# A change to a kernel

A Trainium2 kernel in raw Bass. Each change is traced through the code before it is run; then its result is given, and at the end why.

## The inputs

From the reference program:

~~~python
D_MODEL = 1024
BATCH = 1
SEQ = 1024
DEPTH = 1
DEC_BATCH = 8
DEC_SEQ = 4
PAST_LEN = 4096
PAGE_SIZE = 128
EPS = 1e-6
N_MEM = 256
SSD_HEADS = 8
SSD_HEAD_DIM = 64
SSD_WIDTH = SSD_HEADS * SSD_HEAD_DIM
SSD_GROUPS = 2
SSD_STATE = 128
SSD_CONV = 4
SSD_CHUNK = 128
SSD_CONV_DIM = SSD_WIDTH + 2 * SSD_GROUPS * SSD_STATE
ATT_HEADS = 8
ATT_KV_HEADS = 2
ATT_GROUP = ATT_HEADS // ATT_KV_HEADS
ATT_HEAD_DIM = 64
ATT_WIDTH = ATT_HEADS * ATT_HEAD_DIM
ATT_KV_WIDTH = ATT_KV_HEADS * ATT_HEAD_DIM
WINDOW = 128
ATT_SCALE = ATT_HEAD_DIM ** -0.5
MIX_WIDTH = SSD_WIDTH + ATT_WIDTH
X_HEADS = 4
X_HEAD_DIM = D_MODEL // X_HEADS
X_SCALE = X_HEAD_DIM ** -0.5
D_FF = -(-8 * D_MODEL // (3 * 256)) * 256
IN_SPLITS = (SSD_WIDTH, SSD_CONV_DIM, SSD_HEADS, ATT_WIDTH, ATT_KV_WIDTH, ATT_KV_WIDTH)
IN_DIM = sum(IN_SPLITS)
SPLIT_AT = tuple(int(s) for s in np.cumsum(IN_SPLITS)[:-1])
kernel_name = 'hymba_ssd_swa_sink_memxattn_step'
~~~

The reference program's inputs, by name, type and shape:

~~~text
x_prompt: float32 [1, 1024, 1024]
x_sample: float32 [8, 4, 1024]
state_ssm: float32 [1, 8, 8, 64, 128]
state_conv: float32 [1, 8, 3, 1024]
cache_win_k: float32 [1, 8, 128, 2, 64]
cache_win_v: float32 [1, 8, 128, 2, 64]
cache_mem_k: float32 [1, 8, 256, 4, 256]
cache_mem_v: float32 [1, 8, 256, 4, 256]
mem_prompt: float32 [1, 256, 1024]
g_mix_pre: float32 [1, 1024]
w_in: float32 [1, 1024, 2312]
conv_w: float32 [1, 4, 1024]
conv_b: float32 [1, 1024]
dt_bias: float32 [1, 8]
a_log: float32 [1, 8]
d_skip: float32 [1, 8]
g_ssd_norm: float32 [1, 512]
sinks: float32 [1, 8]
w_out: float32 [1, 1024, 1024]
g_mix_post: float32 [1, 1024]
g_x_pre: float32 [1, 1024]
w_xq: float32 [1, 1024, 1024]
g_mem: float32 [1, 1024]
w_xk: float32 [1, 1024, 1024]
w_xv: float32 [1, 1024, 1024]
w_xo: float32 [1, 1024, 1024]
g_x_post: float32 [1, 1024]
g_ffn_pre: float32 [1, 1024]
w_gate: float32 [1, 1024, 2816]
w_up: float32 [1, 1024, 2816]
w_down: float32 [1, 2816, 1024]
g_ffn_post: float32 [1, 1024]
~~~

## The kernel

This version passes the check below. Parts that the changes do not touch are left out, as marked.

~~~python
from contextlib import ExitStack
import concourse.bass as bass
from concourse import mybir
F32 = mybir.dt.float32
F32R = mybir.dt.float32r
ALU = mybir.AluOpType
ACT = mybir.ActivationFunctionType
ds = bass.ds
P = 128
D = 1024
KT = D // P
SEQ = 1024
NCH = SEQ // P
NB, TS = 8, 4
# ... lines 15 to 19 left out
HD = 64
NST = 128
C_Z, C_XBC, C_DT, C_Q, C_K, C_V = 0, 512, 1536, 1544, 2056, 2184
# ... lines 23 to 29 left out
CREDIT = 32
# ... lines 31 to 36 left out
def ready(n):
    return n + 1 + CREDIT
# ... lines 39 to 42 left out
def build_mixers(nc, spent, io, mixT, residual, ident):
    ctx = ExitStack()
    with ctx:
        def sb(name, shape, dt=F32):
            return ctx.enter_context(nc.sbuf_tensor(name, shape, dt))
        def sem(name):
            spent.append(nc.alloc_semaphore(name=name))
            return spent[-1]
# ... lines 51 to 55 left out
        hn = [sb("a_hn0", [P, D]), sb("a_hn1", [P, D])]
# ... lines 57 to 128 left out
        bank = [ctx.enter_context(nc.psum_tensor(f"bank{n}", [P, 512], F32)) for n in range(8)]
        raw_full = [sem(f"raw_full{n}") for n in range(3)]
        x_full = [sem(f"x_full{n}") for n in range(3)]
        gpre_in, consts_in, consts_done, gmem_in, mem_stored = sem("gpre_in"), sem("consts_in"), sem("consts_done"), sem("gmem_in"), sem("mem_stored")
# ... lines 133 to 139 left out
        S = {n: sem(n) for n in names}
# ... lines 141 to 151 left out
        def credit(eng, who):
            for n in owners[who].split():
                eng.sem_inc(S[n], CREDIT)
# ... lines 155 to 166 left out
        def _(sp):
            sp.dma_start(xt(0), x_rows(0)).then_inc(x_full[0], 16)
            sp.dma_start(gpre[:], row("g_mix_pre").broadcast_to([P, D])).then_inc(gpre_in, 16)
            def load_x(t):
                if t < 9:
                    sp.wait_ge(S["hn_done"], ready(t - 3))
                else:
                    sp.wait_ge(S["hT_done"], ready(2 * (t - 2) + 1))
                    src = io["mem_prompt"][0, P * (t - 9):P * (t - 8), :]
                    sp.dma_start(hn[t % 2][:], src).then_inc(x_full[t % 3], 16)
# ... lines 177 to 179 left out
            def load_panel(n):
# ... lines 181 to 189 left out
                if T_Q <= k < T_K:
                    j = k - T_Q
                    cols = [(C_Q + HD * j, HD), (C_Q + HD * (j + 4), HD)]
# ... lines 193 to 205 left out
            for g in range(3):
                for n in range(NPA * g, NPA * g + NPA):
# ... lines 208 to 213 left out
                    if n == NPA * 2 + 4:
                        sp.wait_ge(S["hn_done"], ready(8))
                        sp.dma_start(gpre[:], row("g_mem").broadcast_to([P, D])).then_inc(gmem_in, 16)
# ... lines 217 to 220 left out
            for a, name, j0, j1 in ((0, "p_mem_k", 0, 8), (1, "p_mem_v", 0, 6), (1, "p_mem_v", 6, 8)):
                sp.wait_ge(S["evac_done"], ready(MEM0 + KT * a + j1 - 1))
                cols = slice(P * j0, P * j1)
# ... lines 224 to 306 left out
        def _(act):
# ... lines 308 to 332 left out
            def dt_part(g, step):
                cols = 24 if g < 2 else 16
                if step == 0:
                    act.wait_ge(S["dt_steps"], ready(6 * g + 1))
                    act.activation(de[:, 0:cols], dna[:, 0:cols], ACT.Exp).then_inc(S["dt_exp"], 1)
                elif step == 1:
                    act.wait_ge(S["dt_steps"], ready(6 * g + 2))
                    act.activation(dl[:, 0:cols], du[:, 0:cols], ACT.Ln).then_inc(S["dt_ln"], 1)
# ... lines 341 to 352 left out
            def gates(g, i):
                c, b, off = 3 * g + i, g % 2, 128 * i
                act.wait_ge(S["zs_done"], ready(c - 1))
                act.activation(tz[:], proj[:, b, T_Z:T_Z + 4, ds(off + 3, P)], ACT.Tanh, scale=0.5).then_inc(S["tanhz_done"], 1)
# ... lines 357 to 361 left out
            def queries(g, i):
                c, b, off = 3 * g + i, g % 2, 128 * i
                act.wait_ge(S["sc_done"], ready(2 * c - 1))
                act.activation(qs[:], proj[:, b, T_Q:T_Q + 4, ds(off + 3, P)], ACT.Copy, scale=0.125).then_inc(S["qs_done"], 1)
                act.wait_ge(S["k_shift"], ready(c))
                act.wait_ge(S["t1_done"], ready(c - 1))
                act.activation(kv[:, 1:3, :], proj[:, b, T_K:T_K + 2, ds(off + 3, P)], ACT.Copy).then_inc(S["kv_done"], 1)
# ... lines 369 to 513 left out
        def _(dve):
            credit(dve, "dve")
            dve.wait_ge(gpre_in, 16)
            def split_lo(n, s3, s2):
                dve.wait_ge(S["hi_done"], ready(n))
                dve.tensor_tensor(w_lo[:, s2], raw[:, s3], w_hi[:, s2].bitcast(F32), ALU.subtract).then_inc(S["lo_done"], 1)
            def norm(t):
# ... lines 521 to 526 left out
                dve.scalar_tensor_tensor(hn[t % 2][0:r, :], x_in(t)[0:r, :], rs[0:r, t:t + 1], gpre[0:r, :], ALU.mult, ALU.mult)\
                    .then_inc(S["hn_done"], 1)
            def norm_evac(t):
                r = group_rows(t)
                c0 = 128 * (t % 3)
                for h in range(2):
                    dve.wait_ge(S["hhi_done"], ready(2 * t + h))
                    dve.tensor_tensor(h_lo[:, 4 * h:4 * h + 4, c0:c0 + r],
                                      bank[2 + h][:, 0:4 * r].rearrange("p (k n) -> p k n", k=4),
                                      h_hi[:, 4 * h:4 * h + 4, c0:c0 + r].bitcast(F32), ALU.subtract).then_inc(S["hlo_done"], 1)
            def dt_part(d, step):
                rows, chunks = P, 3 if d < 2 else 2
                cols = 8 * chunks
# ... lines 540 to 590 left out
            def shift_keys(c):
                dve.wait_ge(S["sc_done"], ready(2 * c - 1))
# ... lines 593 to 622 left out
            def scores(g, i, r):
                c = 3 * g + i
                dve.wait_ge(S["sc_done"], ready(2 * c + r))
                dve.wait_ge(S["mask_done"], ready(c - 1))
                dve.wait_ge(S["pT_done"], ready(4 * c + 2 * r - 1))
                dve.sem_inc(S["scores_open"], 1)
# ... lines 629 to 779 left out
        def _(pe):
# ... lines 781 to 790 left out
            def norm(t):
                r = group_rows(t)
                cl = 3 * (t // 3) - 4
                pe.wait_ge(S["hn_done"], ready(t))
# ... lines 795 to 837 left out
            def scores(c, r):
# ... lines 839 to 842 left out
                mm_.then_inc(S["sc_done"], 1)
# ... lines 844 to 902 left out
            def mem_panel(n):
# ... lines 904 to 911 left out
                if t == 1:
                    mm_.then_inc(S["panel_done"], 1)
                    pe.wait_ge(S["panel_done"], ready(n - 1))
                    pe.sem_inc(S["panel_done"], 1)
# ... lines 916 to 982 left out
def mix_samples(nc, spent, io, mixT, ident, B):
    R = NS
    proj, bank, w = B["proj"], B["bank"], B
# ... lines 986 to 1047 left out
    spent += sems.values()
# ... lines 1049 to 1056 left out
    def sem(name):
        spent.append(nc.alloc_semaphore(name=name))
        return spent[-1]
    loaded, stored, state_full, state_stored = sem("s_loaded"), sem("s_stored"), [sem(f"s_sf{n}") for n in range(4)], [sem("s_ss0"), sem("s_ss1")]
    ctm_done, btm_done, stT_pe, stT_done, yoff_done, ch_done, sdec_done, snew_done = (
        sem(n) for n in "s_ctm s_btm s_stTpe s_stT s_yoff s_ch s_sdec s_snew".split())
# ... lines 1063 to 1065 left out
    def _(sp):
        for s in range(2):
            sp.sem_inc(state_stored[s], 16)
# ... lines 1069 to 1071 left out
        for name, cache in (("s_win_k", "cache_win_k"), ("s_win_v", "cache_win_v")):
            sp.dma_start(io[name][0, :, 0:P - TS], io[cache][0, :, TS:P]).then_inc(stored, 16)
# ... lines 1074 to 1089 left out
        for b in range(NB):
            sp.dma_start(io["s_conv"][0, b], halo[TS * b + 1:TS * b + TS, :]).then_inc(stored, 16)
# ... lines 1092 to 1099 left out
    def credit(eng, *which):
        for s in which:
            eng.sem_inc(s, CREDIT)
# ... lines 1103 to 1127 left out
        for hf in range(2):
# ... lines 1129 to 1199 left out
        for hf in range(2):
# ... lines 1201 to 1214 left out
    def _(dve):
# ... lines 1216 to 1264 left out
        with dve.Fori(0, NB // 4) as i:
            for r in range(4):
                s, n = r % 2, 4 * i + r
                dve.wait_ge(yoff_done, ready(n - 2))
                dve.tensor_tensor(ctm[:, s], xc[:, 6:8, :], bc(mrow[:, ds(n, 1), :], [P, 2, R]), ALU.mult).then_inc(ctm_done, 1)
                dve.wait_ge(ch_done, ready(n - 2))
                dve.tensor_tensor(btm[:, s], bt, bc(blk[:, ds(n, 1), 0:1], [R, 2, P]), ALU.mult).then_inc(btm_done, 1)
                dve.wait_ge(state_full[r], 16 * i + 16)
                dve.wait_ge(state_stored[s], 32 * i + 16 * (r // 2) + 16)
                dve.tensor_tensor(so[:, s], sn[r], bc(decs[:, :, ds(n, 1)], [P, 4, P]), ALU.mult).then_inc(sdec_done, 1)
# ... lines 1275 to 1292 left out
        for hf in range(2):
# ... lines 1294 to 1301 left out
            dve.tensor_tensor(sd[:, h2], nb_[:, h2], sinkr, ALU.subtract).then_inc(*step("dve", f"sd{hf}"))
# ... lines 1303 to 1309 left out
    def _(pe):
# ... lines 1311 to 1397 left out
        for hf in range(2):
# ... lines 1399 to 1421 left out
            for v in range(2):
                cols = slice(HD * v, HD * v + HD)
                pe.matmul(bank[7][:, cols], pn[:, hf, v, :], kvt[:, 0, cols], start=True, stop=False, skip_group_check=True)
                for b in range(4):
                    ins = pe.matmul(bank[7][R * b:R * b + R, cols], pt[:, v, R * b:R * b + R], cv[:, 4 * hf + b, cols],
# ... lines 1427 to 1429 left out
            pe.transpose(bank[4][:, 0:P], att, ident[:]).then_inc(*step("pe", f"aT{hf}"))
            pe.wait_ge(*after("act", f"mixa{hf}"))
# ... lines 1432 to 1439 stand in the diff
    n = 0
    for o in OPERANDS:
        if o == operand:
            return n + i
        n += PARTS[o[0]]
def walk(do):
    panels, post, prea, preb, split = do["panels"], do["post"], do["prea"], do["preb"], do["split"]
    sc, soft, pt, pv, mem = do["sc"], do["soft"], do["pt"], do["pv"], do["mem"]
    split(0)
    do["start"]()
    split(1)
# ... lines 1451 to 1531 left out
    panels("x2", 4, 4)
# ... lines 1533 to 1539 left out
    do["kt"](0, 1)
    pv(6)
    pt(7)
# ... lines 1543 to 1550 stand in the diff
            return ctx.enter_context(nc.sbuf_tensor("b_" + name, shape, dt))
        def sem(name):
            return keep.enter_context(nc.semaphore("b_" + name))
# ... lines 1554 to 1561 stand in the diff
        pm = sb("pm", [P, 2, 4, NMEM])
        pT = sb("pt", [P, 2, KT, P])
        hn = sb("hn", [P, D])
        junk = sb("junk", [P, D])
        gain = sb("gain", [P, 3, D])
        cache = sb("cache", [P, 2, D])
        tmp = sb("tmp", [P, D])
        mhalf = sb("mhalf", [P, 1])
        mstat = sb("stat", [P, 4, 2])
# ... lines 1571 to 1575 left out
        bank = [ctx.enter_context(nc.psum_tensor(f"b_bank{n}", [P, 512], F32)) for n in range(2)]
        pair = {n: ctx.enter_context(nc.psum_tensor(f"b_pair{n}", [P, 1024], F32)) for n in (2, 4, 6)}
        qpad = hn[:].rearrange("p (k i r) -> p k i r", k=KT, i=4)
        kT = (mkT[:], pm[:].rearrange("p s h n -> p (s h) n"))
        sp_ = pT[:, 1].rearrange("p k n -> p (k n)")[:, 0:NMEM]
# ... lines 1581 to 1590 stand in the diff
            dve="lo_done turn_free normed oplo_done hn_done nb_done p_done ptd_done natd_done memout_done scopyd_done slo_done",
            pool="ms_done rstd_done",
            pe="panel_done turn_done sc_done pT_done pv_done natT_done nv_done svT_done")
        S = {n: sem(n) for names in owners.values() for n in names.split()}
        nc.clear_and_free_semaphores(spent)
        scope = ExitStack()
        block = scope.enter_context(nc.Block())
        def credit(eng, who):
            for n in owners[who].split():
                eng.sem_inc(S[n], CREDIT)
        turn = {}
        number = lambda kind, i: turn.setdefault(f"{kind}{i}", len(turn))
        norms = {}
        nothing = dict.fromkeys("panels split sc soft pt pv fill kt ksc".split(), lambda *a: None)
        walk(dict(nothing, start=lambda: None, samples=lambda: None,
                  mem=number, preb=number,
                  post=lambda s, t: (number(s, t), norms.setdefault(("post", s, t), len(norms))),
                  prea=lambda s, t: norms.setdefault(("pre", s, t), len(norms))))
# ... lines 1609 to 1616 left out
        slot_of = lambda operand: OPERANDS.index(operand) % 2
# ... lines 1618 to 1625 left out
            return 4 * (m // 8) + m % 4
        def nat(m):
            return (cache[:], ot[0][:].rearrange("p k n -> p (k n)")[:, 0:2 * D].rearrange("p (m n) -> p m n", m=2), mv[:])[m % 3]
# ... lines 1629 to 1635 stand in the diff
            for i, name in ((0, "g_mix_post"), (1, "g_x_pre"), (2, "g_x_post")):
                sp.dma_start(gain[:, i], io[name].rearrange("(o n) -> o n", o=1).broadcast_to([P, D])).then_inc(gains_full, 16)
            def load_panel(n):
# ... lines 1639 to 1641 left out
                cols = io[name][:, P * j:P * j + P]
                if stage[0] != "w":
                    sp.dma_start(raw[:, n % 4], cols.rearrange("(k p) n -> p k n", p=P)).then_inc(raw_full[n % 4], 16)
                else:
                    sp.dma_start(raw[:, n % 4, 0:4], cols[0:SSD_W].rearrange("(k p) n -> p k n", p=P)).then_inc(raw_full[n % 4], 16)
# ... lines 1647 to 1650 left out
            def load_nat(m):
                name, b = nat_item(m)
                if m < 3:
                    sp.wait_ge(*((S["memout_done"], ready(1)), (S["turn_done"], ready(turn["o5"])),
# ... lines 1655 to 1662 left out
            for n in range(NPANELS):
                if n == 3:
                    for dst, name in ((cache, "p_mem_k"), (mv, "p_mem_v")):
                        sp.dma_start(dst[:], io[name][0, 0].rearrange("(m p) h d -> p m (h d)", p=P)).then_inc(mem_full, 16)
                for stage, g in (("w0", 0), ("w1", 1), ("w2", 2)):
                    if n == FIRST[stage] + (4 if g else 5):
                        sp.wait_ge(S["oplo_done"], ready(part_of(stage, 3)))
                        if g == 2:
                            sp.wait_ge(setup, 2)
# ... lines 1672 to 1677 stand in the diff
                    load_nat(1)
                if n == FIRST["o2"] + 6:
                    for m in range(2, 2 * NB):
# ... lines 1681 to 1683 left out
        def _(pool):
            credit(pool, "pool")
            pool.memset(mhalf[:], -0.5).then_inc(setup, 1)
            pool.wait_ge(setup, 1)
            def stat(n):
                s = n % 4
                pool.wait_ge(S["sq_done"], ready(n))
                pool.wait_ge(S["normed"], ready(n - 4))
                pool.tensor_scalar(mstat2[:, s], mstat[:, s, 0:1], 1.0 / D, EPS, ALU.mult, ALU.add).then_inc(S["ms_done"], 1)
                pool.wait_ge(S["ms_done"], ready(n))
                pool.tensor_tensor(mstat[:, s, 1:2], mstat2[:, s], mhalf[:], ALU.pow).then_inc(S["rstd_done"], 1)
            def split(g):
                if g == 2:
                    pool.wait_ge(S["oplo_done"], ready(part_of("w2", 3)))
                    pool.memset(xt(8), 0.0).then_inc(setup, 1)
            def sc(t):
                if t == 6:
                    pool.wait_ge(S["turn_done"], ready(turn["x8"]))
                    pool.memset(hn[:], 0.0).then_inc(setup, 1)
# ... lines 1703 to 1705 left out
        def x_ready(eng, n, t):
            before = [norms["post", s, u] for s, u in posts if u == t and norms["post", s, u] < n]
            if before:
                eng.wait_ge(S["normed"], ready(max(before)))
        @block.scalar
        def _(act):
# ... lines 1712 to 1716 left out
            def panels(stage, j0, cnt):
                for j in range(j0, j0 + cnt):
                    n = FIRST[stage] + j
                    w = width(stage)
                    dst = ot[OT_SLOT[stage]][:, j, 0:w]
                    act.wait_ge(S["panel_done"], ready(n))
                    act.activation(dst, bank[n % 2][:, 0:w], ACT.Copy).then_inc(S["evac_done"], 1)
                    if n + 2 < NPANELS:
                        hi(n + 2)
            def split(g):
                name = f"w{g}"
# ... lines 1728 to 1734 stand in the diff
                act.wait_ge(S["turn_done"], ready(u))
                act.wait_ge(S["normed"], ready(n - 4))
                act.wait_ge(S["sq_done"], ready(n - 1))
                act.activation(junk[:], pair[2][:], ACT.Square, accum_out=mstat[:, n % 4, 0:1]).then_inc(S["sq_done"], 1)
            def prea(s, t):
                n = norms["pre", s, t]
                x_ready(act, n, t)
                src = xt(t)
                act.wait_ge(S["normed"], ready(n - 4))
# ... lines 1744 to 1753 stand in the diff
                act.wait_ge(S["nb_done"], ready(t))
                act.wait_ge(S["pT_done"], ready(t - 2))
                for h in range(4):
                    ins = act.activation(pm[:, s, h], pair[4][:, NMEM * h:NMEM * h + NMEM], ACT.Exp, bias=nb[:, s, h:h + 1],
                                         scale=1.0 / 16, accum_out=rsum[:, s, h:h + 1])
                ins.then_inc(S["exp_done"], 1)
            def pt(t):
                act.wait_ge(S["pT_done"], ready(t))
                act.wait_ge(S["pv_done"], ready(t - 2))
                act.activation(pT[:, t % 2, 0:4], pair[6][:, 0:512].rearrange("p (k n) -> p k n", k=4), ACT.Copy).then_inc(S["pta_done"], 1)
            def pv(t):
# ... lines 1765 to 1771 stand in the diff
                act.wait_ge(S["evac_done"], ready(FIRST["x2"] + 7))
                if hf:
                    act.wait_ge(S["sc_done"], ready(11))
                for h in range(4):
                    ins = act.activation(qpad.rearrange("p (h e) i (g t) -> p h e i g t", e=2, t=TS)[:, h, :, :, h],
                                         ot[OT_SLOT["x2"]][:, 2 * h:2 * h + 2, 256 + 16 * hf:272 + 16 * hf]
                                         .rearrange("p e (i t) -> p e i t", t=TS), ACT.Copy)
# ... lines 1779 to 1785 left out
            def samples():
                for hf in range(2):
# ... lines 1788 to 1795 left out
                    act.activation(sp_, pair[4][:, 0:NMEM], ACT.Exp, bias=nb[:, t % 2, 0:1], scale=1.0 / 16,
# ... lines 1797 to 1799 left out
                    act.activation(spT, pair[6][:, 512:768], ACT.Copy).then_inc(S["pta_done"], 1)
                    act.wait_ge(S["nv_done"], ready(4 * hf + 3))
                    act.wait_ge(S["svT_done"], ready(hf - 1))
                    act.activation(junk[:, 0:512], pair[6][:, 0:512], ACT.Copy).then_inc(S["scopya_done"], 1)
                    act.wait_ge(S["svT_done"], ready(hf))
                    act.wait_ge(S["panel_done"], ready(last_panel_before("o2")))
                    for h in range(4):
                        ins = act.activation(*picked(op_hi, hf, h), ACT.Copy)
                    ins.then_inc(S["shi_done"], 1)
            def start():
                hi(0)
                hi(1)
            walk(dict(panels=panels, post=post, prea=prea, preb=preb, split=split, sc=lambda t: None, soft=soft, pt=pt, pv=pv,
                      mem=lambda *a: None, start=start, samples=samples, fill=fill, kt=kt, ksc=lambda b: None))
        @block.vector
        def _(dve):
            credit(dve, "dve")
            def lo(n):
                dve.wait_ge(S["hi_done"], ready(n))
                dve.tensor_tensor(w_lo[:, n % 2], raw[:, n % 4], w_hi[:, n % 2].bitcast(F32), ALU.subtract).then_inc(S["lo_done"], 1)
            def panels(stage, j0, cnt):
                for j in range(j0, j0 + cnt):
                    n = FIRST[stage] + j
                    if n + 2 < NPANELS:
                        lo(n + 2)
            def split(g):
                name, w = f"w{g}", GW[g]
# ... lines 1827 to 1834 stand in the diff
                dve.wait_ge(gains_full, 48)
                dve.wait_ge(x_full[t // 3], 48)
                dve.wait_ge(S["normed"], ready(n - 1))
                dve.scalar_tensor_tensor(tmp[:], pair[2][:], mstat[:, n % 4, 1:2], gain[:, GAIN[s]], ALU.mult, ALU.mult)\
                    .then_inc(S["turn_free"], 1)
                dve.wait_ge(S["turn_free"], ready(u))
                dve.tensor_tensor(xt(t), xt(t), tmp[:], ALU.add).then_inc(S["normed"], 1)
            def prea(s, t):
                n = norms["pre", s, t]
# ... lines 1844 to 1850 stand in the diff
                dve.scalar_tensor_tensor(hn[:], src, mstat[:, n % 4, 1:2], gain[:, GAIN[s]], ALU.mult, ALU.mult).then_inc(S["hn_done"], 1)
# ... lines 1852 to 1862 stand in the diff
                u = turn[f"{kind}{i}"]
                dve.wait_ge(S["turn_done"], ready(u))
                dve.tensor_copy(mkT[:, :, P * i:P * i + P], pair[2][:].rearrange("p (k n) -> p k n", k=KT)).then_inc(S["memout_done"], 1)
                dve.wait_ge(S["memout_done"], ready(i))
                dve.sem_inc(S["turn_free"], 1)
            def soft(t, rows=4, shape=None):
                s = t % 2
                dve.wait_ge(S["sc_done"], ready(t if t < 8 else 7 + 4 * (t - 7)))
                dve.wait_ge(S["exp_done"], ready(t - 2))
                dve.tensor_reduce(mx[:, s, 0:rows], pair[4][:, 0:NMEM * rows].rearrange("p (h n) -> p h n", h=rows),
# ... lines 1873 to 1881 left out
            def pt(t):
                dve.wait_ge(S["pT_done"], ready(t))
                dve.wait_ge(S["pv_done"], ready(t - 2))
                dve.tensor_copy(pT[:, t % 2, 4:8], pair[6][:, 512:1024].rearrange("p (k n) -> p k n", k=4)).then_inc(S["ptd_done"], 1)
            def pv(t):
# ... lines 1887 to 1894 stand in the diff
                    dve.wait_ge(*k_place_free(b))
                    dve.tensor_copy(kT[b % 2][:, 4:8, :], pair[6 if b else 2][:].rearrange("p (k n) -> p k n", k=4))\
                        .then_inc(S["natd_done"], 1)
            def samples():
                for hf in range(2):
# ... lines 1900 to 1905 left out
                    dve.tensor_copy(tmp[:, 0:512], pair[6][:, 512:1024]).then_inc(S["scopyd_done"], 1)
                    dve.wait_ge(S["shi_done"], ready(hf))
# ... lines 1908 to 1910 left out
                    ins.then_inc(S["slo_done"], 1)
                dve.wait_ge(S["slo_done"], ready(1))
                dve.sem_inc(S["oplo_done"], 1)
# ... lines 1914 to 1919 left out
        def _(pe):
            credit(pe, "pe")
            def panels(stage, j0, cnt):
                w, name = width(stage), stage
                sl = slot_of(name)
                pe.wait_ge(S["oplo_done"], ready(part_of(name, PARTS[name[0]] - 1)))
                for j in range(j0, j0 + cnt):
                    n = FIRST[stage] + j
                    pe.wait_ge(S["lo_done"], ready(n))
# ... lines 1929 to 1935 stand in the diff
                pe.wait_ge(S["turn_free"], ready(u - 1))
                for k, a in enumerate(srcs):
                    ins = pe.transpose(pair[2][:, P * k:P * k + P], a, ident[:])
                ins.then_inc(S["turn_done"], 1)
            def post(s, t):
                stage = f"{s}{t // 3}"
                pe.wait_ge(S["evac_done"], ready(FIRST[stage] + 7))
                c = P * (t % 3)
# ... lines 1944 to 1949 stand in the diff
                turned(turn[f"{kind}{i}"], [cache[:, i, P * k:P * k + P] for k in range(KT)])
            def sc(t):
                stage = f"x{t // 3}"
                pe.wait_ge(S["evac_done"], ready(FIRST[stage] + 7))
# ... lines 1954 to 1956 left out
                for h in range(4):
                    for e in range(2):
                        ins = pe.matmul(pair[4][:, NMEM * h:NMEM * h + NMEM], ot[OT_SLOT[stage]][:, 2 * h + e, c:c + P],
                                        mkT[:, 2 * h + e, :], start=(e == 0), stop=(e == 1))
                ins.then_inc(S["sc_done"], 1)
            def pt(t):
                pe.wait_ge(S["p_done"], ready(3 * t + 2))
                if t:
                    c = t - 1
                    pe.wait_ge(S["oplo_done"], ready(part_of(f"o{c // 3}", c % 3)))
# ... lines 1967 to 1969 left out
            def pv(t):
                pe.wait_ge(S["pta_done"], ready(t))
                pe.wait_ge(S["ptd_done"], ready(t))
                if t == 0:
                    pe.wait_ge(mem_full, 32)
# ... lines 1975 to 1980 left out
            def kt(b, q):
# ... lines 1982 to 1984 left out
                if b == 0:
                    pe.wait_ge(*((S["nata_done"], ready(0)) if q else (S["turn_free"], ready(turn["o5"]))))
                elif q == 0:
                    pe.wait_ge(S["nata_done"], ready(b - 1))
                    pe.wait_ge(*((S["natd_done"], ready(0)) if b == 1 else (S["slo_done"], ready(b // 4 - 1))))
                else:
                    pe.wait_ge(*((S["natd_done"], ready(b - 1)) if b > 1 else (S["oplo_done"], ready(part_of("o2", 1)))))
# ... lines 1992 to 1995 left out
            def ksc(b):
# ... lines 1997 to 2004 left out
                ins.then_inc(S["sc_done"], 1)
            def samples():
                for hf in range(2):
# ... lines 2008 to 2023 left out
                    for i in range(4):
# ... lines 2025 to 2027 left out
                        for c in range(2):
                            for e in range(2):
                                ins = pe.matmul(pair[6][32 * i:32 * i + 32, 512 * c:512 * c + 512],
# ... lines 2031 to 2035 left out
                    for k in range(KT):
                        src = junk if k < 4 else tmp
                        ins = pe.transpose(pair[2][:, P * k:P * k + P], src[:, P * (k % 4):P * (k % 4) + P], ident[:])
                    ins.then_inc(S["svT_done"], 1)
            walk(dict(panels=panels, post=post, prea=lambda *a: None, preb=preb, split=lambda g: None, sc=sc,
# ... lines 2041 to 2047 stand in the diff
    DOWN = 2 * KT
    UNITS = GUP + DOWN
    with ctx:
        def sb(name, shape, dt=F32):
            return ctx.enter_context(nc.sbuf_tensor("f_" + name, shape, dt))
        def sem(name):
            return keep.enter_context(nc.semaphore("f_" + name))
# ... lines 2055 to 2062 stand in the diff
        hn = sb("hn", [P, D])
        gain = sb("gain", [P, 3, D])
        mhalf = sb("mhalf", [P, 1])
        st = {k: sb("st" + k, [P, 3]) for k in ("pre", "post")}
        bank = [ctx.enter_context(nc.psum_tensor(f"f_bank{n}", [P, 512], F32)) for n in range(4)]
        pair = [ctx.enter_context(nc.psum_tensor(f"f_pair{n}", [P, 1024], F32)) for n in range(2)]
        tmp = sb("tmp", [P, D])
        raw_full = [sem(f"raw_full{n}") for n in range(4)]
        gpre_full, gains_full, setup, stored = sem("gpre_full"), sem("gains_full"), sem("setup"), sem("stored")
        owners = dict(
            act="hi_done silu_done ahi_done ot_done presq_done postsq_done xhi_done",
            dve="lo_done gu_done alo_done hn_done xlo_done scaled_done x_done",
            pool="prems_done prers_done postms_done postrs_done",
# ... lines 2076 to 2092 stand in the diff
                f["post"](g - 1, 1)
                f["gate4"](g, 1, False)
                f["post"](g - 1, 2)
                with eng.Fori(0, GUP // 4 - 3) as i:
                    f["gate4"](g, i + 2, False)
                f["gate4"](g, GUP // 4 - 1, True)
                if g < 2:
                    with eng.Fori(0, 3) as i:
                        f["down4"](g, i, False, lambda u: f["pre"](g + 1, i, u))
                    f["down4"](g, 3, True, lambda u: None)
                else:
                    with eng.Fori(0, 3) as i:
# ... lines 2105 to 2108 left out
        scope = ExitStack()
        block = scope.enter_context(nc.Block())
        @block.sync
# ... lines 2112 to 2118 stand in the diff
                    sp.wait_ge(S["x_done"], ready(t + 3))
                    sp.dma_start(io["y"](t), xt(g, i)[0:group_rows(t)]).then_inc(stored, 16)
            for g in range(3):
# ... lines 2122 to 2127 stand in the diff
                    if u < GUP:
                        j = u // 2
                        w = io["w_up" if u % 2 else "w_gate"][:, P * j:P * j + P]
# ... lines 2131 to 2140 left out
        def _(pool):
            credit(pool, "pool")
            pool.memset(mhalf[:], -0.5).then_inc(setup, 1)
            pool.wait_ge(setup, 1)
            def stat(kind, t):
                a = st[kind]
                pool.wait_ge(S[kind + "sq_done"], ready(t))
                pool.wait_ge(S[kind + "rs_done"], ready(t - 1))
                pool.tensor_scalar(a[:, 1:2], a[:, 0:1], 1.0 / D, EPS, ALU.mult, ALU.add).then_inc(S[kind + "ms_done"], 1)
# ... lines 2150 to 2157 stand in the diff
                if g < 2:
                    for i in range(3):
                        stat("pre", 3 * (g + 1) + i)
            for i in range(3):
                stat("post", 9 + i)
        @block.scalar
        def _(act):
# ... lines 2165 to 2178 left out
            def gate4(g, it, last):
                w = GW[g]
                for s in range(4):
# ... lines 2182 to 2189 left out
                    if s % 2:
                        act.wait_ge(S["gu_done"], ready(q))
                        act.activation(a_hi[:, ds(j, 1), 0:w], sg[:, s // 2:s // 2 + 1, 0:w], ACT.Copy).then_inc(S["ahi_done"], 1)
# ... lines 2193 to 2202 left out
            def pre(g, i, where):
                t = 3 * g + i
                if where == 0:
                    if g == 2:
                        act.wait_ge(S["x_done"], ready(2))
                    act.wait_ge(S["prems_done"], ready(t - 1))
                    if g:
                        act.wait_ge(S["x_done"], ready(3 * g - 1))
                    act.wait_ge(S["presq_done"], ready(t - 1))
                    act.activation(tmp[:], xt(g, i), ACT.Square, accum_out=st["pre"][:, 0:1]).then_inc(S["presq_done"], 1)
# ... lines 2213 to 2219 stand in the diff
                act.wait_ge(S["postT_done"], ready(t))
                act.wait_ge(S["postms_done"], ready(t - 1))
                act.wait_ge(S["presq_done"], ready(3 * min(g + 1, 2) + 2))
# ... lines 2223 to 2225 left out
                hi(0, 0, 0, KT)
                hi(1, 1, 0, KT)
            walk(act, dict(gate4=gate4, down4=down4, pre=pre, post=post, start=start))
# ... lines 2229 to 2235 stand in the diff
                    .then_inc(S["lo_done"], 1)
            def ahead(g, it, last, s, kt, next_kt):
                if last and s >= 2 and g == 2 and kt == HK:
                    return
                lo(UNITS * g + it * 4 + s + 2, (s + 2) % 4, next_kt if last and s >= 2 else kt)
            def gate4(g, it, last):
                w = GW[g]
                for s in range(4):
# ... lines 2244 to 2252 left out
                    if s % 2:
                        dve.wait_ge(S["ahi_done"], ready(q))
                        dve.tensor_tensor(a_lo[:, ds(j, 1), 0:w], sg[:, h, 0:w], a_hi[:, ds(j, 1), 0:w].bitcast(F32),
                                          ALU.subtract).then_inc(S["alo_done"], 1)
            def down4(g, it, last, pre):
                for s in range(4):
                    ahead(g, it + GUP // 4, last, s, HK, KT)
                    pre(s)
            def pre(g, i, where):
                t = 3 * g + i
# ... lines 2263 to 2268 stand in the diff
                        .then_inc(S["hn_done"], 1)
# ... lines 2270 to 2276 stand in the diff
                dve.wait_ge(gains_full, 32)
                dve.wait_ge(S["postrs_done"], ready(t))
                dve.scalar_tensor_tensor(tmp[:], post_pair(i)[:], st["post"][:, 2:3], gain[:, 1 if g < 0 else 2], ALU.mult, ALU.mult)\
# ... lines 2280 to 2285 left out
            walk(dve, dict(gate4=gate4, down4=down4, pre=pre, post=post, start=start))
        @block.tensor
        def _(pe):
# ... lines 2289 to 2296 left out
            def gate4(g, it, last):
                w = GW[g]
                pe.wait_ge(S["xlo_done"], ready(3 * g + 2))
# ... lines 2300 to 2303 left out
            def down4(g, it, last, pre):
                w = GW[g]
                for s in range(4):
# ... lines 2307 to 2311 left out
                    pre(s)
            def pre(g, i, where):
# ... lines 2314 to 2324 stand in the diff
                if g >= 0:
                    pe.wait_ge(S["ot_done"], ready(KT * g + KT - 1))
                pe.wait_ge(S["xlo_done"], ready(3 * min(g + 1, 2) + 2))
                pe.wait_ge(S["scaled_done"], ready(t - 2))
                for k in range(KT):
                    ins = pe.transpose(post_pair(i)[:, P * k:P * k + P], ot[:, k, P * i:P * i + P], ident[:])
                ins.then_inc(S["postT_done"], 1)
            walk(pe, dict(gate4=gate4, down4=down4, pre=pre, post=post, start=lambda: None))
        scope.close()
def hymba_step(nc, io):
    with ExitStack() as keep:
        xm = keep.enter_context(nc.sbuf_tensor("xm", [P, 3, 3 * D], F32))
        ident = keep.enter_context(nc.sbuf_tensor("ident", [P, P], F32))
# ... lines 2338 to 2345 stand in the diff
        "g_ffn_post"]
_STATES = 9
_OUTS = dict(y_prompt=(1, SEQ, D), y_sample=(NB, TS, D), p_ssm=(1, 1, HEADS, HD, NST), p_conv=(1, 1, 3, XBC),
             p_win_k=(1, 1, P, 2, HD), p_win_v=(1, 1, P, 2, HD), p_mem_k=(1, 1, NMEM, 4, 256), p_mem_v=(1, 1, NMEM, 4, 256),
             s_ssm=(1, NB, HEADS, HD, NST), s_conv=(1, NB, 3, XBC), s_win_k=(1, NB, P, 2, HD), s_win_v=(1, NB, P, 2, HD))
def _io(nc, arrays):
    io = {}
    for i, name in enumerate(_INS):
        ap = nc.dram_tensor(name, arrays[name].shape, F32, kind="ExternalInput").ap()
        io[name] = ap if i < _STATES else ap[0]
    for name, shape in _OUTS.items():
        io[name] = nc.dram_tensor(name, shape, F32, kind="ExternalOutput").ap()
# ... lines 2358 to 2371 left out
~~~

## The check

Each version is built for the chip and then run in the instruction-level simulator with its race detector on. The run must end, and the outputs must be finite and agree with the reference within bounds. A version can fail by a data race, a semaphore race, a deadlock, NaN or inf, wrong values, a read of memory that it has not written, or a refusal by the build. The simulator fills memory that was never written with NaN and refuses most reads of bytes that still belong to an earlier tile.

## Change 1, to the kernel above

~~~diff
--- before.py
+++ after.py
@@ -1432,8 +1432,8 @@
     in_block.close()
 STAGES = ("w0", "w1", "w2", "x0", "x1", "o0", "o1", "x2", "o2")
 FIRST = {s: KT * n for n, s in enumerate(STAGES)}
-OPERANDS = ("w0", "w1", "w2", "x0", "x1", "o0", "o1", "x2", "o2")
-PARTS = {"w": 4, "x": 3, "o": 3}
+OPERANDS = ("w0", "w1", "w2", "x0", "x1", "o0", "o1", "x2", "o2", "f0")
+PARTS = {"w": 4, "x": 3, "o": 3, "f": 3}
 OT_SLOT = dict(w0=0, w1=1, w2=0, x0=1, x1=0, o0=1, o1=0, x2=1, o2=0)
 NPANELS = KT * len(STAGES)
 def part_of(operand, i):
@@ -1543,8 +1543,17 @@
     do["ksc"](0)
     pv(7)
     do["samples"]()
-    panels("o2", 0, 8)
-def build_cross(nc, keep, io, xm, ot_last, ident, spent):
+    prea("f", 0)
+    panels("o2", 0, 1)
+    preb("f", 0)
+    prea("f", 1)
+    panels("o2", 1, 2)
+    preb("f", 1)
+    prea("f", 2)
+    panels("o2", 3, 2)
+    preb("f", 2)
+    panels("o2", 5, 3)
+def build_cross(nc, keep, io, xm, ot_last, next_hi, next_lo, ident, spent):
     ctx = ExitStack()
     with ctx:
         def sb(name, shape, dt=F32):
@@ -1554,8 +1563,8 @@
         raw = sb("raw", [P, 4, KT, P])
         w_hi = sb("whi", [P, 2, KT, P], F32R)
         w_lo = sb("wlo", [P, 2, KT, P], F32R)
-        op_hi = sb("ophi", [P, 2, KT, 384], F32R)
-        op_lo = sb("oplo", [P, 2, KT, 384], F32R)
+        op_hi = [sb("ophi", [P, KT, 384], F32R), next_hi]
+        op_lo = [sb("oplo", [P, KT, 384], F32R), next_lo]
         ot = [ot_last, sb("ot", [P, KT, 384])]
         mkT = sb("mk", [P, KT, NMEM])
         mv = sb("mv", [P, 2, D])
@@ -1581,10 +1590,10 @@
         spT = pT[:, 1].rearrange("p k n -> p (k n)")[:, 256:512]
         mixg = lambda g: xm[:, g, :].rearrange("p (k n) -> p k n", n=384)
         xt = lambda t: xm[:, t // 3, D * (t % 3):D * (t % 3 + 1)]
-        GAIN = dict(w=0, x=1, o=2)
+        GAIN = dict(w=0, x=1, o=2, f=0)
         raw_full = [sem(f"raw_full{n}") for n in range(4)]
         x_full = [sem(f"x_full{g}") for g in range(3)]
-        mem_full, gains_full, setup = sem("mem_full"), sem("gains_full"), sem("setup")
+        mem_full, gains_full, gffn_full, setup = sem("mem_full"), sem("gains_full"), sem("gffn_full"), sem("setup")
         nat_full = [sem(f"nat_full{n}") for n in range(3)]
         owners = dict(
             act="hi_done evac_done sq_done ophi_done exp_done pta_done nata_done qpad_done scopya_done shi_done",
@@ -1629,7 +1638,7 @@
         def k_place_free(b):
             return (S["sc_done"], ready(7)) if b == 0 else (S["pT_done"], ready(7)) if b == 1 else (S["sc_done"], ready(6 + b))
         def picked(op, hf, h):
-            out = op[:, slot_of("o2"), 2 * h:2 * h + 2, 256 + 16 * hf:272 + 16 * hf].rearrange("p e (i t) -> p e i t", t=TS)
+            out = op[slot_of("o2")][:, 2 * h:2 * h + 2, 256 + 16 * hf:272 + 16 * hf].rearrange("p e (i t) -> p e i t", t=TS)
             return out, pair[2][:].rearrange("p (h e i g t) -> p h e i g t", h=4, e=2, i=4, t=TS)[:, h, :, :, h]
         @block.sync
         def _(sp):
@@ -1672,6 +1681,9 @@
                         for i in range(3):
                             t = 3 * g + i
                             sp.dma_start(xt(t)[0:group_rows(t)], io["x"](t)).then_inc(x_full[g], 16)
+                if n == FIRST["x1"]:
+                    sp.wait_ge(S["normed"], ready(norms["post", "w", 8]))
+                    sp.dma_start(gain[:, 0], io["g_ffn_pre"].rearrange("(o n) -> o n", o=1).broadcast_to([P, D])).then_inc(gffn_full, 16)
                 if n == FIRST["o0"]:
                     load_nat(0)
                 if n == FIRST["x2"] + 6:
@@ -1728,7 +1740,7 @@
                 w = GW[g]
                 for i in range(4):
                     act.wait_ge(S["panel_done"], ready(last_panel_before(name)))
-                    act.activation(op_hi[:, slot_of(name), 2 * i:2 * i + 2, 0:w], mixg(g)[:, 2 * i:2 * i + 2, 0:w], ACT.Copy)\
+                    act.activation(op_hi[slot_of(name)][:, 2 * i:2 * i + 2, 0:w], mixg(g)[:, 2 * i:2 * i + 2, 0:w], ACT.Copy)\
                         .then_inc(S["ophi_done"], 1)
             def post(s, t):
                 n, u = norms["post", s, t], turn[f"{s}{t}"]
@@ -1744,10 +1756,10 @@
                 act.wait_ge(S["sq_done"], ready(n - 1))
                 act.activation(junk[:], src, ACT.Square, accum_out=mstat[:, n % 4, 0:1]).then_inc(S["sq_done"], 1)
             def preb(s, t):
-                name, c = f"x{t // 3}", t % 3
+                name, c = f"{s}{t // 3}", t % 3
                 act.wait_ge(S["turn_done"], ready(turn[f"{s}{t}"]))
                 act.wait_ge(S["panel_done"], ready(last_panel_before(name)))
-                act.activation(op_hi[:, slot_of(name), :, P * c:P * c + P], pair[2][:].rearrange("p (k n) -> p k n", k=KT), ACT.Copy)\
+                act.activation(op_hi[slot_of(name)][:, :, P * c:P * c + P], pair[2][:].rearrange("p (k n) -> p k n", k=KT), ACT.Copy)\
                     .then_inc(S["ophi_done"], 1)
             def soft(t):
                 s = t % 2
@@ -1765,7 +1777,7 @@
                 name, c = f"o{t // 3}", t % 3
                 act.wait_ge(S["pv_done"], ready(t))
                 act.wait_ge(S["panel_done"], ready(last_panel_before(name)))
-                act.activation(op_hi[:, slot_of(name), :, P * c:P * c + P], pair[6][:].rearrange("p (k n) -> p k n", k=KT), ACT.Copy)\
+                act.activation(op_hi[slot_of(name)][:, :, P * c:P * c + P], pair[6][:].rearrange("p (k n) -> p k n", k=KT), ACT.Copy)\
                     .then_inc(S["ophi_done"], 1)
             def fill(hf):
                 act.wait_ge(setup, 3)
@@ -1827,8 +1839,8 @@
                 for i in range(4):
                     k = slice(2 * i, 2 * i + 2)
                     dve.wait_ge(S["ophi_done"], ready(part_of(name, i)))
-                    dve.tensor_tensor(op_lo[:, slot_of(name), k, 0:w], mixg(g)[:, k, 0:w],
-                                      op_hi[:, slot_of(name), k, 0:w].bitcast(F32), ALU.subtract).then_inc(S["oplo_done"], 1)
+                    dve.tensor_tensor(op_lo[slot_of(name)][:, k, 0:w], mixg(g)[:, k, 0:w],
+                                      op_hi[slot_of(name)][:, k, 0:w].bitcast(F32), ALU.subtract).then_inc(S["oplo_done"], 1)
             def post(s, t):
                 n, u = norms["post", s, t], turn[f"{s}{t}"]
                 dve.wait_ge(S["rstd_done"], ready(n))
@@ -1844,7 +1856,10 @@
                 src = xt(t)
                 dve.wait_ge(S["rstd_done"], ready(n))
                 dve.wait_ge(gains_full, 48)
-                prev = [v for k, v in turn.items() if k[0] == "x" and v < turn[f"{s}{t}"]]
+                if s == "f":
+                    dve.wait_ge(gffn_full, 16)
+                    dve.wait_ge(S["sc_done"], ready(15))
+                prev = [v for k, v in turn.items() if k[0] in "xf" and v < turn[f"{s}{t}"]]
                 if prev:
                     dve.wait_ge(S["turn_done"], ready(max(prev)))
                 x_ready(dve, n, t)
@@ -1852,11 +1867,11 @@
                 dve.wait_ge(S["hn_done"], ready(hn_write[s, t]))
                 dve.sem_inc(S["normed"], 1)
             def preb(s, t):
-                name, c = f"x{t // 3}", t % 3
+                name, c = f"{s}{t // 3}", t % 3
                 sl, cols = slot_of(name), slice(P * c, P * c + P)
                 dve.wait_ge(S["ophi_done"], ready(part_of(name, c)))
-                dve.tensor_tensor(op_lo[:, sl, :, cols], pair[2][:].rearrange("p (k n) -> p k n", k=KT),
-                                  op_hi[:, sl, :, cols].bitcast(F32), ALU.subtract).then_inc(S["oplo_done"], 1)
+                dve.tensor_tensor(op_lo[sl][:, :, cols], pair[2][:].rearrange("p (k n) -> p k n", k=KT),
+                                  op_hi[sl][:, :, cols].bitcast(F32), ALU.subtract).then_inc(S["oplo_done"], 1)
                 dve.wait_ge(S["oplo_done"], ready(part_of(name, c)))
                 dve.sem_inc(S["turn_free"], 1)
             def mem(kind, i):
@@ -1887,8 +1902,8 @@
                 name, c = f"o{t // 3}", t % 3
                 sl, cols = slot_of(name), slice(P * c, P * c + P)
                 dve.wait_ge(S["ophi_done"], ready(part_of(name, c)))
-                dve.tensor_tensor(op_lo[:, sl, :, cols], pair[6][:].rearrange("p (k n) -> p k n", k=KT),
-                                  op_hi[:, sl, :, cols].bitcast(F32), ALU.subtract).then_inc(S["oplo_done"], 1)
+                dve.tensor_tensor(op_lo[sl][:, :, cols], pair[6][:].rearrange("p (k n) -> p k n", k=KT),
+                                  op_hi[sl][:, :, cols].bitcast(F32), ALU.subtract).then_inc(S["oplo_done"], 1)
             def kt(b, q):
                 if q == 1:
                     dve.wait_ge(S["natT_done"], ready(2 * b + b // 4 + 1))
@@ -1929,7 +1944,7 @@
                     pe.wait_ge(S["evac_done"], ready(n - 2))
                     for k in range(KT):
                         for m, (a, b) in enumerate(((w_hi, op_hi), (w_hi, op_lo), (w_lo, op_hi))):
-                            ins = pe.matmul(bank[n % 2][:, 0:w], a[:, n % 2, k, :], b[:, sl, k, 0:w],
+                            ins = pe.matmul(bank[n % 2][:, 0:w], a[:, n % 2, k, :], b[sl][:, k, 0:w],
                                             start=(k == 0 and m == 0), stop=(k == KT - 1 and m == 2))
                     ins.then_inc(S["panel_done"], 1)
             def turned(u, srcs, w=P):
@@ -1944,6 +1959,8 @@
                 turned(turn[f"{s}{t}"], [ot[OT_SLOT[stage]][:, k, c:c + P] for k in range(KT)])
             def preb(s, t):
                 pe.wait_ge(S["hn_done"], ready(hn_write[s, t]))
+                if s == "f":
+                    pe.wait_ge(S["slo_done"], ready(1))
                 turned(turn[f"{s}{t}"], [hn[:, P * k:P * k + P] for k in range(KT)])
             def mem(kind, i):
                 pe.wait_ge(mem_full, 32)
@@ -2041,7 +2058,7 @@
                       soft=lambda t: None, pt=pt, pv=pv, mem=mem, start=lambda: None, samples=samples,
                       fill=lambda hf: None, kt=kt, ksc=ksc))
         scope.close()
-def build_ffn(nc, keep, io, xm, ot, ident):
+def build_ffn(nc, keep, io, xm, ot, x_hi, x_lo, ident):
     ctx = ExitStack()
     HK = FT // 2
     GUP = 2 * FT
@@ -2055,8 +2072,6 @@
         raw = sb("raw", [P, 4, HK, P])
         w_hi = sb("whi", [P, 2, HK, P], F32R)
         w_lo = sb("wlo", [P, 2, HK, P], F32R)
-        x_hi = sb("xhi", [P, KT, 384], F32R)
-        x_lo = sb("xlo", [P, KT, 384], F32R)
         a_hi = sb("ahi", [P, FT, 384], F32R)
         a_lo = sb("alo", [P, FT, 384], F32R)
         sg = sb("sg", [P, 2, 384])
@@ -2076,17 +2091,13 @@
             pe="unit_done preT_done postT_done")
         S = {n: sem(n) for names in owners.values() for n in names.split()}
         def credit(eng, who):
+            made = "presq_done prems_done prers_done hn_done preT_done xhi_done xlo_done".split()
             for n in owners[who].split():
-                eng.sem_inc(S[n], CREDIT)
+                eng.sem_inc(S[n], CREDIT + (3 if n in made else 0))
         xt = lambda g, i: xm[:, g, ds(D * i, D)]
-        pre_pair = lambda g, i: pair[1] if g else pair[i % 2]
         post_pair = lambda i: pair[i % 2]
         def walk(eng, f, loops=True):
-            for i in range(3):
-                f["pre"](0, i, 0)
             f["start"]()
-            for i in range(3):
-                f["pre"](0, i, 1)
             for g in range(3):
                 f["gate4"](g, 0, False)
                 f["post"](g - 1, 0)
@@ -2112,7 +2123,6 @@
         def _(sp):
             def load_gain(i, name, sem_):
                 sp.dma_start(gain[:, i], io[name].rearrange("(o n) -> o n", o=1).broadcast_to([P, D])).then_inc(sem_, 16)
-            load_gain(0, "g_ffn_pre", gpre_full)
             def store(g):
                 for i in range(3):
                     t = 3 * g + i
@@ -2122,6 +2132,7 @@
                 for u in range(UNITS):
                     n = UNITS * g + u
                     if n == 4:
+                        load_gain(0, "g_ffn_pre", gpre_full)
                         load_gain(1, "g_x_post", gains_full)
                         load_gain(2, "g_ffn_post", gains_full)
                     sp.wait_ge(S["lo_done"], ready(n - 4))
@@ -2150,8 +2161,6 @@
                 pool.wait_ge(S[kind + "ms_done"], ready(t))
                 pool.wait_ge(S["hn_done" if kind == "pre" else "scaled_done"], ready(t - 1))
                 pool.tensor_tensor(a[:, 2:3], a[:, 1:2], mhalf[:], ALU.pow).then_inc(S[kind + "rs_done"], 1)
-            for i in range(3):
-                stat("pre", i)
             for g in range(3):
                 for i in range(3):
                     stat("post", 3 * g + i)
@@ -2213,7 +2222,7 @@
                 if where == 1:
                     act.wait_ge(S["preT_done"], ready(t))
                     act.wait_ge(S["unit_done"], ready(UNITS * (g - 1) + GUP - 1) if g else CREDIT)
-                    act.activation(x_hi[:, :, ds(P * i, P)], pre_pair(g, i)[:].rearrange("p (k n) -> p k n", k=KT), ACT.Copy)\
+                    act.activation(x_hi[:, :, ds(P * i, P)], pair[1][:].rearrange("p (k n) -> p k n", k=KT), ACT.Copy)\
                         .then_inc(S["xhi_done"], 1)
             def post(g, i):
                 t = 3 * (g + 1) + i
@@ -2229,7 +2238,6 @@
         @block.vector
         def _(dve):
             credit(dve, "dve")
-            dve.wait_ge(gpre_full, 16)
             def lo(n, s, kt):
                 dve.wait_ge(S["hi_done"], ready(n))
                 dve.tensor_tensor(w_lo[:, s % 2, 0:kt], raw[:, s, 0:kt], w_hi[:, s % 2, 0:kt].bitcast(F32), ALU.subtract)\
@@ -2263,6 +2271,7 @@
                 if where == 0:
                     if g == 2:
                         dve.wait_ge(S["x_done"], ready(2))
+                    dve.wait_ge(gpre_full, 16)
                     dve.wait_ge(S["prers_done"], ready(t))
                     dve.wait_ge(S["preT_done"], ready(t - 1))
                     dve.scalar_tensor_tensor(hn[:], xt(g, i), st["pre"][:, 2:3], gain[:, 0], ALU.mult, ALU.mult)\
@@ -2270,7 +2279,7 @@
                 if where == 1:
                     dve.wait_ge(S["xhi_done"], ready(t))
                     cols = ds(P * i, P)
-                    dve.tensor_tensor(x_lo[:, :, cols], pre_pair(g, i)[:].rearrange("p (k n) -> p k n", k=KT),
+                    dve.tensor_tensor(x_lo[:, :, cols], pair[1][:].rearrange("p (k n) -> p k n", k=KT),
                                       x_hi[:, :, cols].bitcast(F32), ALU.subtract).then_inc(S["xlo_done"], 1)
             def post(g, i):
                 t = 3 * (g + 1) + i
@@ -2314,11 +2323,11 @@
                 t = 3 * g + i
                 if where == 1:
                     pe.wait_ge(S["hn_done"], ready(t))
-                    pe.wait_ge(S["xlo_done"], ready(t - 1 if g else t - 2))
+                    pe.wait_ge(S["xlo_done"], ready(t - 1))
                     if g:
                         pe.wait_ge(S["scaled_done"], ready(3 * g - 1))
                     for k in range(KT):
-                        ins = pe.transpose(pre_pair(g, i)[:, P * k:P * k + P], hn[:, P * k:P * k + P], ident[:])
+                        ins = pe.transpose(pair[1][:, P * k:P * k + P], hn[:, P * k:P * k + P], ident[:])
                     ins.then_inc(S["preT_done"], 1)
             def post(g, i):
                 t = 3 * (g + 1) + i
@@ -2338,8 +2347,10 @@
         spent = []
         build_mixers(nc, spent, io, lambda g: xm[:, g, :].rearrange("p (k n) -> p k n", n=384), xm, ident)
         ot_last = keep.enter_context(nc.sbuf_tensor("ot_last", [P, KT, 384], F32))
-        build_cross(nc, keep, io, xm, ot_last, ident, spent)
-        build_ffn(nc, keep, io, xm, ot_last, ident)
+        next_hi = keep.enter_context(nc.sbuf_tensor("next_hi", [P, KT, 384], F32R))
+        next_lo = keep.enter_context(nc.sbuf_tensor("next_lo", [P, KT, 384], F32R))
+        build_cross(nc, keep, io, xm, ot_last, next_hi, next_lo, ident, spent)
+        build_ffn(nc, keep, io, xm, ot_last, next_hi, next_lo, ident)
 _INS = ["x_prompt", "x_sample", "state_ssm", "state_conv", "cache_win_k", "cache_win_v", "cache_mem_k", "cache_mem_v",
         "mem_prompt", "g_mix_pre", "w_in", "conv_w", "conv_b", "dt_bias", "a_log", "d_skip", "g_ssd_norm", "sinks", "w_out",
         "g_mix_post", "g_x_pre", "w_xq", "g_mem", "w_xk", "w_xv", "w_xo", "g_x_post", "g_ffn_pre", "w_gate", "w_up", "w_down",
~~~

### Trace

1. Hunks in order.
- OPERANDS gains "f0", PARTS gains f: 3.
- `walk` interleaves prea/preb("f", 0..2) with the o2 panels, after `samples`.
- op_hi/op_lo become lists: entry 0 local, entry 1 `next_hi`/`next_lo`.
- GAIN f=0; new semaphore `gffn_full`; `picked` re-indexed.
- SP reloads gain[:, 0] at n == FIRST["x1"].
- ACT split, preb and pv are re-indexed; preb is named by `{s}{t // 3}`.
- DVE gets the same re-indexing; prea "f" waits `gffn_full` and `sc_done`.
- PE matmul is re-indexed; preb "f" waits `slo_done`.
- build_ffn drops its own x_hi/x_lo and the group-0 pre-norm, adds 3 credits to seven semaphores, moves the gpre load, and uses pair[1] only.
- hymba_step allocates next_hi/next_lo.

2. Slots. `slot_of` is the index mod 2: w0 0, w1 1, w2 0, x0 1, x1 0, o0 1, o1 0, x2 1, o2 0, f0 1. So f0 lands in entry 1, which is next_hi/next_lo, and o2 stays in the local buffer. The last earlier reader of entry 1 is the x2 panel run, panels 56 to 63. ACT's preb waits `S["panel_done"], ready(last_panel_before(name))`. The body of `last_panel_before` is left out. The o2 panels read entry 0, so writing entry 1 during them meets no reader there.

3. Space. The two buffers are KT*384*4 = 12288 bytes per partition each. They replace half of the cross buffers and all of x_hi/x_lo in the FFN. Each phase's sum is therefore unchanged by them. This closes.

4. gain[:, 0]. Slot 0 held g_mix_post, read by post("w", t). SP waits `S["normed"], ready(norms["post", "w", 8])` before overwriting it, and `normed` is an increment on the add that follows that read on DVE. The new reader waits `gffn_full` 16. Could the SP wait itself block? DVE's `panels` runs `lo(n + 2)`, so x0 j=6 (n=30) needs panel 32's load, which now sits behind post w8. Whether post("w", 8) precedes that in `walk` is in omitted lines, so this stays open.

5. hn. The buffer is also qpad, read by ksc. Sample scores have `sc_done` indices 8 to 15, and DVE waits `ready(15)` before writing hn for "f". The pair[2] reads by the sample picking end with `slo_done` index 1, and PE waits `ready(1)` before transposing into pair[2]. The transposes of consecutive f tiles out of hn are covered by `k[0] in "xf"` with `turn_done`. These close.

6. Counting of the operand parts. `part_of` sums PARTS: w0 0-3, w1 4-7, w2 8-11, x0 12-14, x1 15-17, o0 18-20, o1 21-23, x2 24-26, o2 27-29, f0 30-32. Do both `ophi_done` and `oplo_done` actually reach 30 increments before f0's first?

7. oplo_done. split gives 12. preb "x" for t 0..8 gives 9. pv for t 0..7 gives 8. That is 29 increments, indices 0 to 28 once all are done. The sample part of o2 (t = 8) has no pv; DVE's samples end with `dve.wait_ge(S["slo_done"], ready(1))` and `dve.sem_inc(S["oplo_done"], 1)`, which supplies index 29. The first f increment is therefore index 30, agreeing with part_of("f0", 0). This count closes.

8. ophi_done. ACT gives 12 from split, 9 from preb "x", 8 from pv: again 29, indices 0 to 28. In ACT's samples, the writes into op_hi for o2 are
`ins = act.activation(*picked(op_hi, hf, h), ACT.Copy)` followed by `ins.then_inc(S["shi_done"], 1)`.
They count on `shi_done`, not `ophi_done`, and `def start()` follows directly. There is no sem_inc twin of DVE's. Could an omitted line supply it? The omitted pieces of ACT's samples lie inside `for hf in range(2)`, ahead of these copies, around the Exp and the spT copy. An unconditional increment there would add two, not one. In the old kernel nothing printed needed index 29: PE's o2 panels wait `oplo_done` only, and the highest DVE wait on `ophi_done` was part_of("o2", 1) = 28. So the printed code leaves the count one short, and the diff adds nothing to it.

9. Running f0 with these numbers. Before it, `ophi_done` = 32 + 29 = 61.
- preb("f", 0): PE transposes into pair[2] and raises `turn_done`. ACT copies into op_hi[1] and raises `ophi_done` to 62.
- DVE: `dve.wait_ge(S["ophi_done"], ready(part_of(name, c)))` with part 30 waits for 30 + 1 + 32 = 63. The value is 62.
- The next increment would be ACT's preb("f", 1). ACT first waits `turn_done` of turn f1.
- PE's f1 transposes go through `turned`, which waits `pe.wait_ge(S["turn_free"], ready(u - 1))`. That is raised for f0 by DVE's `dve.sem_inc(S["turn_free"], 1)`, which stands after the blocked wait on the same DVE stream.
- PE's f1 also waits `hn_done` from DVE's prea("f", 1), behind the same block.
So DVE waits for ACT, ACT for PE, and PE for DVE. No other engine owns `ophi_done`.

10. Earlier faults? With every f0 value short by one, no access races first: DVE stops before reading. The o2 panel 0 can finish, since its operand wait is `oplo_done` index 29, which is met.

11. FFN side. Seven pre semaphores start at CREDIT + 3, so `ready(t - 1)` for t = 3 is ready(2) = 35, met by the credits. `xlo_done` ready(2) for gate4 of g = 0 is likewise met. gpre is loaded at n == 4 and DVE waits `gpre_full` in pre, before its first read. The transposes all use pair[1], formerly the choice for g > 0. These close, but the kernel does not get that far.

12. Weighing. The one-short `ophi_done` is met on every schedule on the printed lines: the old code never counted the sample part of o2 on it, while the new wait assumes it did. The SP wait of step 4, if it failed, would also be a hang. The residual doubt is an increment in an omitted line of ACT. The forecast is a deadlock at DVE's preb("f", 0).

Verdict before the run: it deadlocks (chance of passing: 10 in 100).

### Result

The version deadlocked.

~~~text
DeadlockException: Deadlock detected!
simulate(): machine quiescent with 6 timeline(s) still parked — deadlock:
  Core 0: ACT waits for PE, PE waits for DVE, DVE waits for ACT.
  The program has branches, so an instruction said to be still to come may never run.
  Core 0: ACT is stuck at I-7461 (EventSemaphore, just before kernel.py:1762): b_turn_done (Sem248) is 59 and must be >= 60. PE I-10814 (Matmult, kernel.py:1953) would add 1, but comes 8 instructions after I-10806, where PE is stuck; 1 more instruction would add to it.
  Core 0: PE is stuck at I-10806 (EventSemaphore, just before kernel.py:1953): b_hn_done (Sem237) is 42 and must be >= 43. DVE I-8063 (TensorScalarPtr, kernel.py:1866) would add 1, but comes 5 instructions after I-8054, where DVE is stuck; 1 more instruction would add to it.
  Core 0: DVE is stuck at I-8054 (TensorTensor, kernel.py:1873): b_ophi_done (Sem226) is 62 and must be >= 63. ACT I-7462 (Activation, kernel.py:1762) would add 1, but comes 1 instruction after I-7461, where ACT is stuck; 1 more instruction would add to it.
  Core 0: PL is stuck at I-6782 (EventSemaphore, just before kernel.py:1704): b_sq_done (Sem225) is 58 and must be >= 59. ACT I-7466 (Activation, kernel.py:1757) would add 1, but comes 3 instructions after I-7461, where ACT is stuck.
  Core 0: SP is stuck at I-6640 (DMACopy, kernel.py:1653): b_lo_done (Sem233) is 99 and must be >= 100. DVE I-8067 (TensorTensor, kernel.py:1831) would add 1, but comes 7 instructions after I-8054, where DVE is stuck; 4 more instructions would add to it.
~~~

## Trying a fix

Step 8 of the trace found it. DVE's `b_ophi_done` stands at 62 and must reach 63, since part 30 of f0 also counts o2's sample part. ACT, PE, PL and SP only follow. A repair must supply ACT's single increment for index 29, once `shi_done` index 1 is in.

~~~diff
--- before.py
+++ after.py
@@ -1819,4 +1819,6 @@
                         ins = act.activation(*picked(op_hi, hf, h), ACT.Copy)
                     ins.then_inc(S["shi_done"], 1)
+                act.wait_ge(S["shi_done"], ready(1))
+                act.sem_inc(S["ophi_done"], 1)
             def start():
                 hi(0)
~~~

The increment brings `ophi_done` to 62 before f0 and to 63 with f0's copy, so parts 30 to 32 meet their waits. The new wait rests only on ACT's own finished copies and adds no cycle. DVE's pv(7) wait precedes it through the sample chain, so no increment should overtake. The remaining risk is the FFN side with its preset credits, which has not yet run; its printed counts agree, so passing is likely. Chance of passing: 85 in 100.

The patched version passed the check.

The run confirms that the missing count was the fault and that the FFN side holds under the simulator; the patched version was not run on a chip. The patch cures the fault and keeps the whole change. The added wait orders the new increment after ACT's own copies for both halves. This increment is not the only possible repair, as the try's "must" suggests: letting f0's waits on `ophi_done` count one less would address the same shortfall, but that was not run. The forecast's sample chain after pv(7) rests partly on left-out PE lines.

## Why change 1 failed

The rule comes from the code: `part_of` sums every earlier entry of PARTS, so a wait for a part on `ophi_done` or `oplo_done` counts on one increment of that semaphore for every earlier part. Before the change no operand followed o2, and no printed wait needed `ophi_done` past index 28. The Trainium skill's page on debugging hangs names unsatisfiable semaphore waits as a usual cause, so a chip would likely hang too (not run).

The trace in hindsight. Step 8 decided it, with the arithmetic of step 9. Step 9 names both `turn_free` and `hn_done` for PE; the message parks PE on `hn_done`, the earlier wait in the code.

Step 4 left open a hang at SP's wait on `normed`. SP is parked in `load_panel` on `lo_done` 100 = `ready(67)`; the wait line is left out, and with the four `raw` slots it would be panel 71's. The value 99 means that panel 66 was loaded and split, so SP had passed panel 32. Steps 2 and 4 met left-out lines, `last_panel_before` and part of `walk`; step 8 reasoned over the omitted ACT lines, and the count of 62 bears it out. The pass of the patched version supports step 11's closing of the FFN side. What steps 1 and 11 say of `pair[1]` holds for the `pre` transposes only: `post` still alternates through `post_pair`.

To carry over. When a change appends an operand to a list whose position sets semaphore targets, recount every semaphore indexed by it on each producing engine, including earlier parts that signalled on a different semaphore because nothing later counted them.
